# A change to a kernel

A Trainium2 kernel in raw Bass. Each change is traced through the code before it is run; then its result is given, and at the end why.

## The inputs

From the reference program:

~~~python
D_MODEL = 1024
BATCH = 1
SEQ = 512
DEPTH = 1
N_META = 16
D_MIX = 2 * D_MODEL
D_SSD = D_MIX // 2
SSD_HEAD_DIM = 64
SSD_HEADS = D_SSD // SSD_HEAD_DIM
SSD_GROUPS = 2
SSD_HEADS_PER_GROUP = SSD_HEADS // SSD_GROUPS
SSD_STATE = 128
SSD_CONV = 4
SSD_CHUNK = 256
D_XBC = D_SSD + 2 * SSD_GROUPS * SSD_STATE
D_S5 = D_MIX - D_SSD
S5_GROUP_WIDTH = 16
S5_GROUPS = D_S5 // S5_GROUP_WIDTH
S5_STATE = 64
D_FF = 4 * D_MODEL
D_IN_PROJ = D_SSD + D_XBC + SSD_HEADS + D_S5
NORM_EPS = 1e-5
DT_MIN = 0.001
DT_MAX = 0.1
_first_inputs = first_inputs
_narrow_inputs = first_inputs
DEPTH_2 = 2
CTX_LEN = 256
GRID_W = 64
CONV_DIM = 512
CONV_K = 31
NA_HEADS = 8
HEAD_DIM = 64
NA_DIM = NA_HEADS * HEAD_DIM
NA_KH_MAX = 8
NA_KW = 16
ROPE_THETA = 10000.0
FFN_DIM = 2816
FFN_CONV_K = 3
N_BRANCH = 2
EPS = 1e-6
GLU_END = 2 * CONV_DIM
QKV_END = GLU_END + 3 * NA_DIM
IN_DIM = QKV_END + N_BRANCH * D_MODEL
_drawn_inputs = setup_inputs
def setup_inputs(seed=0):
    out = dict(first_inputs(seed))
    for name, value in second_inputs(seed + 1).items():
        if name != "x":
            out[name + "_2"] = value
    return out
def setup_inputs(seed=0):
    import zlib
    import numpy as np
    out = dict(_drawn_inputs(seed))
    spreads = {}
    factors = {'lam_re': 6.675,
     'ctx_2': 2.748,
     'norm1_g_2': 8.0,
     'conv_dw_b_2': 8.0,
     'conv_ln_g_2': 8.0,
     'conv_ln_b_2': 8.0,
     'na_rpb_2': 8.0,
     'norm2_g_2': 6.392,
     'ffn_dw_b_2': 6.896,
     'final_norm_g_2': 2.837}
    for name, (base, spread) in spreads.items():
        noise = np.random.default_rng([zlib.crc32(name.encode()), seed]).standard_normal(out[name].shape)
        drawn = base * np.exp(spread * noise) if base else spread * noise
        out[name] = jnp.asarray(drawn.astype(out[name].dtype))
    for name, factor in factors.items():
        out[name] = (out[name] * factor).astype(out[name].dtype)
    return out
~~~

## The kernel

This version passes the check below. Parts that the changes do not touch are left out, as marked.

~~~python
import itertools
import math
import numpy as np
import concourse.bass as bass
import concourse.mybir as mybir
from concourse.alu_op_type import AluOpType as ALU
F32 = mybir.dt.float32
F32R = mybir.dt.float32r
ACT = mybir.ActivationFunctionType
AX = mybir.AxisListType
P = 128
DM = 1024
NT = DM // P
SEQ, N_META = 512, 16
TM = SEQ + N_META
HALF = TM // 2
SSD_HEADS, HEAD, STATE = 16, 64, 128
XBC_TILES = (DM + 4 * STATE) // P
CHUNK = 128
NCH = 5
FRONT = NCH * CHUNK - TM
S5_G, S5_H, S5_P = 64, 16, 64
LB = 8
NB = TM // LB
NB0 = N_META // LB
NPAIR = S5_G // 2
NBW = NB - 1
S5_KEPT = (2 * 16 + 2 * 9 + 2 * 8 + 1) * NPAIR
FF1 = 4 * DM
CTX = 256
CONV, KTAP = 512, 31
PADT = KTAP // 2
POOL_TAPS = 22
PHASES_DVE = 3
NH, DH = 8, 64
FF2_TILES = 22
CHUNKS2 = [(0, 8), (8, 8), (16, 6)]
GW, GH = 64, 8
NEG = -1e30
ROUND = 12582912.0
TWO_PI_HI, TWO_PI_LO = 6.28125, 2 * math.pi - 6.28125
R = 4
CREDIT = 4
U_U, U_DT, U_XBC, U_Z = 0, 8, 9, 21
U_OUT1, U_GLU, U_OUT2, U_FF = 29, 37, 53, 61
# ... lines 46 to 52 stand in the diff
N_LAYER = 20 + 24 + 8 + 16 + 8 + 16 + 8 + 12 + 8
N_WHOLE = 52
N_UNITS = N_B1 + N_WHOLE + 2 * N_LAYER + 8
WHOLE = (N_B1, N_B1 + N_WHOLE)
WIN_AT = [0, 1, 3, 4]
MIX = {2: (4, 0), 3: (5, 1)}
VEC = {}
def vec_layout():
    at = 0
    for name, n in ([("g_mix", 8), ("cw0", 12), ("cw1", 12), ("cw2", 12), ("cw3", 12), ("cb", 12),
                     ("dtb", 1), ("alog", 1), ("dskip", 8), ("g_ssd", 8), ("b_glu", 16), ("g_s5", 8),
                     ("g_mlp", 8), ("g_final", 8), ("gf2", 8), ("c", 16), ("eps5", 1), ("eps6", 1), ("halfpi", 1), ("one", 1)]
                    + [(f"{n}{l}", k) for l in range(2) for n, k in
                       (("bada", 48), ("n1", 8), ("n2", 8), ("dw", 4 * KTAP), ("dwb", 4), ("lng", 4), ("lnb", 4),
                        ("fw0", 44), ("fw1", 44), ("fw2", 44), ("fb", 44))]):
        VEC[name] = (at, n)
        at += n
    return at
NVEC = vec_layout()
CONST = {"ident": 0, "ones": 128, "ones512": 256, "tri": 384, "rot": 512, "cos": 640, "sin": 1152, "keep": 1664}
NCONST = 1664 + NCH * CHUNK
class Steps:
    def __init__(self, sem, names, first=0):
        self.sem, self.names, self.n = sem, names, len(names)
        self.first, self.taken = first, 0
    def part(self, passes):
        s = Steps(self.sem, self.names, self.taken)
        self.taken += passes
        return s
    def credit(self, eng):
        eng.nop().then_inc(self.sem, CREDIT * self.n)
    def past(self, step, i=0, back=0):
        return (i + (self.first + CREDIT - back)) * self.n + self.names.index(step) + 1
def build(nc, A, out, ud, yd, pd):
    base, K = 16640, 1024
    def at(name, shape, offset, dt=F32):
        assert base + offset + int(np.prod(shape[1:])) * 4 <= 229368, name
        return nc.alloc_sbuf_tensor_at(name, shape, dt, offset=base + offset, align_bytes=4)
    def sem(name):
        return nc.alloc_semaphore(name)
    def steps(name, *names):
        s = Steps(sem(name), names)
        every_steps.append(s)
# ... lines 96 to 176 left out
    def split_hi(act, g, i=0, rb=0):
        if g >= N_UNITS or whole(g):
            return
        s, rnd = slot(g, i, rb)
        act.wait_ge(landed[s], (raw_round(g, i, rb) + 1) * 16)
        act.wait_ge(unit_done[s], rnd + 1)
        act.activation(whi[:, s], wraw[:, s], ACT.Copy).then_inc(hi_done[s], 1)
# ... lines 184 to 194 left out
    def act_units(act, U, n, per=4):
        def body(i):
            for j in range(per):
                split_hi(act, U + j + R, i, per // R)
# ... lines 199 to 209 left out
    def pe_unit(pe, g, i, rb, xh, xl, T, nk=8, dual=False, wide=False, c0=0, more=None, half=None):
# ... lines 211 to 213 left out
        def product(w, x, kt, start, stop):
# ... lines 215 to 217 left out
            if more:
                last = second(pe, s, w, more[x is xl], kt, start, stop)
# ... lines 220 to 238 left out
    def pe_quad(pe, g, i, rb, xh, xl, T, nk=8, hi=None, lo=None, wide=False, c0=0, more=None, between=None, held=None, early=None):
        tail = nk - 2
        def product(j, w, x, kt, start=False, stop=False):
# ... lines 242 to 244 left out
            if more:
                last = second(pe, s, w, more[x is xl], kt, start, stop)
# ... lines 247 to 348 left out
    def norm_first_act(act):
        n = NORM["mix"]
        norm_root_act(act, n, TM, "eps5")
        for g in range(R - 1):
            split_hi(act, g)
        for kt in range(NT):
            norm_hi_act(act, n, kt, TM)
            if kt == 1:
                split_hi(act, R - 1)
# ... lines 358 to 503 left out
    def proj_act(act):
        for m in range(NT):
# ... lines 506 to 511 left out
            split_hi(act, U_U + m + R)
# ... lines 513 to 518 left out
        split_hi(act, U_DT + R)
# ... lines 520 to 527 left out
        for m in range(XBC_TILES):
# ... lines 529 to 534 left out
            split_hi(act, U_XBC + m + R)
# ... lines 536 to 538 left out
        for m in range(NT):
# ... lines 540 to 542 left out
            if m < R:
                split_hi(act, U_Z + m + R)
# ... lines 545 to 565 left out
            o = cac[:, j % 2]
            for k in range(3):
                ins = dve.scalar_tensor_tensor(o, cin[:, j % 2, k:k + TM], col(f"cw{k}", m), o, ALU.mult, ALU.add)
                if k < 2:
                    dve.drain()
            ins.then_inc(s_conv.sem, 1)
            dve.drain()
        for c in range(PHASES_DVE):
            s5_phases(dve, c)
    s_cs = sem("silu_c")
    ar = at("ar", [P, 512], O_C + 4 * CONST["keep"])
    s_ar = sem("ada_rows_zeroed")
    f_c, f_r = steps("ada_turned", "cols"), steps("ada_scalar", "rows", "ada")
    def ada_pe(pe, first, last):
        for u in range(first, last):
            j = u % 16
            s, rnd = ada_slot(u)
            if j == 0 and u > ADA_SSD:
                pe.wait_ge(f_r.sem, f_r.past("rows", u // 16 - 1))
            pe.wait_ge(ada_landed[s], (rnd + 1) * 16)
            w = wada[:, s].rearrange("p (k a) m -> p k (a m)", k=2)
            for h in range(2):
                kt, part = divmod(2 * j + h, 4)
                ins = pe.matmul(ps[32 * part:32 * part + 2, 3, :], cs[:, kt], w[:, h], start=kt == 0, stop=kt == 7)
            ins.then_inc(ada_used, 1)
    def ada_rows(act, a):
        act.wait_ge(ada_used, 16 * a + 16)
        act.wait_ge(f_c.sem, f_c.past("cols", a, 1))
        for part in range(4):
            h = slice(32 * part, 32 * part + 2)
            ins = act.activation(ar[h], ps[h, 3, :], ACT.Copy)
        ins.then_inc(f_r.sem, 1)
    def turned_bank(a):
        return 3 if a < ADA_SSD // 16 else 0
    def ada_cols(act, a):
        act.wait_ge(f_c.sem, f_c.past("cols", a))
        cols = ps[:, turned_bank(a), 0:32].rearrange("p (j a c) -> p a j c", j=4, a=4)
        act.activation(mod[:, :].rearrange("p l m c -> p (l m c)")[:, 32 * a:32 * a + 32].rearrange("p (a j c) -> p a j c", a=4, j=4),
                       cols, ACT.Copy).then_inc(f_r.sem, 1)
    def ada_turn(pe, a):
        pe.wait_ge(f_r.sem, f_r.past("rows", a))
        pe.wait_ge(f_r.sem, f_r.past("ada", a, 1))
        pick = ident.rearrange("p (a b) -> p a b", a=4)[:, :, 0:2]
# ... lines 609 to 615 stand in the diff
            b = colr(f"bada{l}", 48).unsqueeze(2).to_broadcast([P, 48, 2])
            dve.tensor_tensor(mod[:, l], mod[:, l], b, ALU.add)
        dve.drain()
        for l in range(2):
            for k, off in ((0, 8), (1, 32)):
                g = colr(f"n{k + 1}{l}", 8).unsqueeze(2).to_broadcast([P, 8, 2])
                dve.tensor_scalar(gm[:, l, k], mod[:, l, off:off + 8], 1.0, None, ALU.add)
                dve.drain()
                dve.tensor_tensor(gm[:, l, k], gm[:, l, k], g, ALU.mult)
        dve.drain()
    Y = at("Y", [P, NT, SEQ], O_HC)
    XS = O_HC + 16 * K
    xdt = at("xdt", [P, 16, HEAD], XS)
    xe = at("xe", [P, 16, HEAD], XS + 4096)
    btok = at("btok", [P, 2, STATE], XS + 8192)
    cbm = at("cbm", [P, 2, CHUNK], XS + 9216)
    st = at("st", [P, 2, 16, HEAD], XS + 10240)
    ce = at("ce", [P, 16, CHUNK], XS + 18432)
    eb = at("eb", [P, 16, CHUNK], XS + 26624)
    assert XS + 26624 == O_HH + K
    wd = at("wd", [P, 2, 16, CHUNK], O_H)
    d_pro, d_scal, d_exps = (steps("ssd_chunk_sums", "pro"), steps("ssd_scalars", "scal"), steps("ssd_decays", "exps"))
    d_xt, d_tb, d_bc, d_y, d_st = (steps("ssd_x_turned", "xt"), steps("ssd_b_turned", "tb"), steps("ssd_rows", "bc"),
                                   steps("ssd_y", "y"), steps("ssd_states", "st"))
    d_min, d_yv, d_xe, d_cb, d_wm, d_sv = (steps("ssd_clamped", "min"), steps("ssd_y_read", "yv"), steps("ssd_x_to_end", "xe"),
                                           steps("ssd_cb_masked", "cb"), steps("ssd_weights", "wm"), steps("ssd_state", "sv"))
    d_eb, d_w, d_bt, d_sd = (steps("ssd_growth", "eb"), steps("ssd_decayed", "w"), steps("ssd_b_kept", "bt"),
                             steps("ssd_state_decayed", "sd"))
    d_ce, d_gp, d_gd, d_sq = (steps("ssd_c_scaled", "ce"), steps("ssd_gated", "g"), steps("ssd_last_gated", "g"),
                              steps("ssd_squares", "sq"))
    d_ph, d_pp = sem("s5_phases_kept"), sem("s5_last_phases_kept")
    def chunk(c):
        return slice(c * CHUNK, (c + 1) * CHUNK)
    def heads_of(q):
        return slice(4 * q, 4 * q + 4)
    def group(g):
        return slice(8 * g, 8 * g + 8)
    def ssd_prologue_pe(pe):
        all_freed(pe, U_OUT1)
        pe.wait_ge(s_dtd.sem, s_dtd.past("dt"))
        for c in range(NCH):
            for k in range(2):
                pe.transpose(ps[:, 3, 64 + 32 * c + 16 * k:80 + 32 * c + 16 * k], ad[:, k, chunk(c)], ident[0:16, 0:16])
# ... lines 659 to 706 left out
    def ssd_pe(pe):
        ssd_prologue_pe(pe)
        ssd_turn_pe(pe, 0)
        for c in range(1, NCH):
            a = 16 * (c - 1)
            ada = lambda b, e: ada_pe(pe, a + b, a + e) if c < NCH - 1 else None
            ssd_rows_pe(pe, c, 0)
            ssd_rows_pe(pe, c, 1)
            if c > 1:
                ada_turn(pe, c - 2)
                ssd_y_pe(pe, c - 1, 0)
                pe.wait_ge(f_r.sem, f_r.past("ada", c - 2))
# ... lines 719 to 721 left out
            ada(0, 2)
            ssd_rows_pe(pe, c, 2)
            ada(2, 4)
# ... lines 725 to 727 left out
            ada(4, 8)
# ... lines 729 to 731 left out
            ada(8, 14)
            if c < NCH - 1:
                ssd_state_pe(pe, c)
            ada(14, 16)
# ... lines 736 to 764 left out
    def ssd_act(act):
# ... lines 766 to 769 left out
        for c in range(1, NCH):
            for g in range(2):
                ssd_grow_act(act, c, 2 * g)
                ssd_grow_act(act, c, 2 * g + 1)
                if c > 1 and g == 0:
                    ada_cols(act, c - 2)
# ... lines 776 to 779 left out
            if c < NCH - 1:
                ada_rows(act, c - 1)
            if c > 1:
                ssd_square_act(act, c - 1)
            if c == NCH - 1:
                act.wait_ge(ada_used, ADA_SSD)
                for g in range(U_OUT1, U_OUT1 + R):
                    split_hi(act, g)
# ... lines 788 to 890 left out
    def add_pe(pe, U, n, xh, xl, T, nk=8, hi=None, lo=None, more=None):
        pe_quad(pe, U, 0, 0, xh, xl, T, nk, hi=hi, lo=lo, more=more)
        loop(pe, n - 1, lambda i: [pe_unit(pe, U + R + j, i, 1, xh, xl, T, nk, more=more) for j in range(4)])
# ... lines 894 to 918 left out
    def add_norm_act(act, U, n, src, T):
        added = lambda e, kt: e.wait_ge(acc_free[(U + kt) % R], read_out(U + kt))
        root_ahead(act)
        for m in range(NT):
            split_hi(act, U + m + R)
# ... lines 924 to 975 left out
    f_tab, f_v, f_l = steps("s5_tables", "tab"), steps("s5_scan", "rot", "sp"), steps("s5_lo", "lo")
    f_hd, f_w, f_y = steps("s5_head", "bat", "k"), steps("s5_states", "w"), steps("s5_output", "y")
# ... lines 978 to 1081 left out
    def s5_load(sp, i):
        if i >= 3:
            sp.wait_ge(f_y.sem, f_y.past("y", i - 3))
        for k in range(LB):
            sp.dma_start(u3[i % 3][16 * k:16 * k + 16], ud[i].rearrange("(g h) (k c) -> k h g c", g=8, k=LB)[k]).then_inc(s_u3[i % 3], 16)
    def y_way(i):
        return 2 if i == NT - 1 else i % 2
    def s5_y_back(eng, i):
        eng.wait_ge(s_yw[y_way(i)], 128 * (1 if i == NT - 1 else i // 2 + 1))
        if i >= 2:
            eng.wait_ge(f_l.sem, f_l.past("lo", i - 2))
        eng.dma_start(yf[:, i % 2], yd[i % 2]).then_inc(s_yr[i], 16)
    def s5_tables(dve, i):
# ... lines 1095 to 1097 left out
                          d5[:, 8 * i:8 * i + 8].unsqueeze(2).to_broadcast([16, 8, 16]), ALU.mult)
        b = cab[:, i % 2]
        def product(o, n, x, w, neg):
            ta, tb, tc, td = (t[:, 0:4 * n * 16].rearrange("p (q k h) -> p q k h", q=4, k=n) for t in (t1, t2, t3, t4))
            xx = tuple(v.unsqueeze(2).to_broadcast([P, 4, n, 16]) for v in x)
            ww = tuple(v.rearrange("p k q -> p q k").unsqueeze(3).to_broadcast([P, 4, n, 16]) for v in w)
            dve.tensor_tensor(ta, xx[0], ww[0], ALU.mult)
            dve.tensor_tensor(tb, xx[1], ww[1], ALU.mult)
            dve.tensor_tensor(tc, xx[0], ww[1], ALU.mult)
            dve.tensor_tensor(td, xx[1], ww[0], ALU.mult)
            dve.drain()
            if neg:
                dve.wait_ge(f_y.sem, f_y.past("y", i, 2))
            dve.tensor_tensor(o[:, 0], ta, tb, ALU.subtract)
            if neg:
                ins = dve.scalar_tensor_tensor(o[:, 1].rearrange("p q k h -> p (q k h)"), tc.rearrange("p q k h -> p (q k h)"),
                                               -1.0, td.rearrange("p q k h -> p (q k h)"), ALU.mult, ALU.subtract)
            else:
                ins = dve.tensor_tensor(o[:, 1], tc, td, ALU.add)
            dve.drain()
            return ins
        product(ba, 8, (s5bar[:, 0, pr], s5bar[:, 1, pr]), (s5pwr[:, 0, :, pr], s5pwr[:, 1, :, pr]), False)
        product(b, 9, (cc5[:, 0, pr], cc5[:, 1, pr]), (s5pw[:, 0, :, pr], s5pw[:, 1, :, pr]), True).then_inc(f_tab.sem, 1)
    def s5_scan(dve, i):
        pr = slice(4 * i, 4 * i + 4)
        dve.wait_ge(f_w.sem, f_w.past("w", i))
        if i == 2 * PHASES_DVE:
            dve.wait_ge(d_pp, 1)
        n = 8 * NBW
        e = tuple(ej[:, r, pr].unsqueeze(1).to_broadcast([P, 2, 4, NBW]) for r in range(2))
        w = ps[:, 4:6, 0:4 * NBW].rearrange("p r (q c) -> p r q c", q=4)
        ta, tb = (t[:, 0:n].rearrange("p (r q c) -> p r q c", r=2, q=4) for t in (t1, t2))
        dve.tensor_tensor(ta, w, e[0], ALU.mult)
        dve.tensor_tensor(tb, w, e[1], ALU.mult).then_inc(f_v.sem, 1)
        dve.drain()
        dve.tensor_tensor(vv[:, 0], ta[:, 0], tb[:, 1], ALU.add)
        dve.tensor_tensor(vv[:, 1], ta[:, 1], tb[:, 0], ALU.subtract)
        dve.drain()
        dve.tensor_tensor_scan(sv[:, :].rearrange("p r q c -> p (r q c)"), dec[:, i % 2].rearrange("p r q c -> p (r q c)"),
                               vv[:, :].rearrange("p r q c -> p (r q c)"), 0.0, ALU.mult, ALU.add)
        dve.drain()
        ta, tb = (t[:, 0:8 * (NBW - 1)].rearrange("p (r q c) -> p r q c", r=2, q=4) for t in (t1, t2))
        e = tuple(ej[:, r, pr, 1:].unsqueeze(1).to_broadcast([P, 2, 4, NBW - 1]) for r in range(2))
        dve.tensor_tensor(ta, sv[:, :, :, 1:], e[0], ALU.mult)
        dve.tensor_tensor(tb, sv[:, :, :, 1:], e[1], ALU.mult)
        dve.drain()
        dve.tensor_tensor(spv[:, 0], ta[:, 0], tb[:, 1], ALU.subtract)
        dve.tensor_tensor(spv[:, 1], tb[:, 0], ta[:, 1], ALU.add).then_inc(f_v.sem, 1)
        dve.drain()
    def s5_lo(dve, i):
        dve.wait_ge(f_h.sem, f_h.past("hi", i))
        dve.tensor_tensor(hlo[:, i], yf[:, i % 2], hhi[:, i].bitcast(F32), ALU.subtract).then_inc(f_l.sem, 1)
    def s5_begin_dve(dve):
        dve.memset(dec[:, :, :, :, 0], 0.0)
        dve.memset(mt[:, :], 0.0).then_inc(s_m0, 1)
    def s5_dve(dve):
        for i in range(NT):
            s5_scan(dve, i)
            if i + 2 < NT:
                s5_tables(dve, i + 2)
            if i >= 2:
                s5_lo(dve, i - 2)
        s5_lo(dve, NT - 2)
# ... lines 1161 to 1167 stand in the diff
        last.then_inc(f_hd.sem, 1)
    def kernel_out(i, p, g):
        if g and i:
            return ps[0:16, 6 + p // 2, 256 + p % 2 * P:256 + (p % 2 + 1) * P]
        return ps[0:16, head_bank(i) + 2 + g, p * P:(p + 1) * P]
    def s5_k_pe(pe, i):
        pe.wait_ge(f_a.sem, f_a.past("kac", i, 1))
        if i >= 2:
            pe.wait_ge(f_g.sem, f_g.past("g", i - 2))
        def lags(p, r):
            for g in range(2):
                h = slice(64 * g, 64 * g + 64)
                last = pe.matmul(kernel_out(i, p, g), ba[h, r, p, LB - 1],
                                 cab[h, i % 2, r, p, 0:8].rearrange("p k h -> p (k h)"), start=r == 0, stop=r == 1)
            return last
        for p in range(4):
            lags(p, 0)
            for g in range(2):
                pe.matmul(kernel_out(i, p, g)[:, 0:16], ident[0:16, 0:16], dd[:, i % 2, 2 * p + g], start=False, stop=False)
            last = lags(p, 1)
        last.then_inc(f_hd.sem, 1)
    def s5_w_pe(pe, i):
        pe.wait_ge(f_a.sem, f_a.past("bat", i))
        pe.wait_ge(f_v.sem, f_v.past("rot", i, 1))
        pe.wait_ge(s_u3[i % 3], 128 * (i // 3 + 1))
        for p in range(4):
            for r in range(2):
                for g in range(2):
                    last = pe.matmul(ps[64 * g:64 * g + 64, 4 + r, p * NBW:(p + 1) * NBW],
                                     bat[:, r, p, 64 * g:64 * g + 64], u3[i % 3][:, 2 * p + g, 0:NBW], start=True, stop=True)
        last.then_inc(f_w.sem, 1)
    def s5_y_pe(pe, i, between):
        n = NBW - 1
        pe.wait_ge(f_v.sem, f_v.past("sp", i))
        pe.wait_ge(f_g.sem, f_g.past("g", i, 1))
        pe.wait_ge(f_a.sem, f_a.past("kac", min(i + 1, NT - 1)))
        for p in range(4):
            for r in range(2):
                for half in range(2):
                    for g in range(2):
                        h = slice(64 * g, 64 * g + 64)
                        pe.matmul(ps[64 * half:64 * half + 64, 6 + g, p * n:(p + 1) * n],
                                  cab[h, i % 2, r, p, 1 + 4 * half:5 + 4 * half].rearrange("p k h -> p (k h)"), spv[h, r, p],
                                  start=p == 0 and r == 0, stop=False)
        between()
        pe.wait_ge(f_d[i % 2], 128 * (i // 2 + 1))
        for p in range(4):
            for g in range(2):
                for half in range(2):
                    last = pe.matmul(ps[64 * half:64 * half + 64, 6 + g, p * n:(p + 1) * n],
                                     mt[:, i % 2, 2 * p + g, 64 * half:64 * half + 64], u3[i % 3][:, 2 * p + g, NB0:], start=False, stop=p == 3)
        last.then_inc(f_y.sem, 1)
    def s5_pe(pe):
        pe.wait_ge(s_m0, 1)
        s5_w_pe(pe, 0)
        all_freed(pe, U_GLU)
        s5_bat_pe(pe, 1)
        s5_k_pe(pe, 1)
        for i in range(NT):
# ... lines 1227 to 1238 stand in the diff
                s5_bat_pe(pe, i + 2)
                s5_k_pe(pe, i + 2)
            more(6, 8)
    def head_bank(i):
        return 0 if i else 4
    def s5_bat_act(act, i):
        b = head_bank(i)
        act.wait_ge(f_hd.sem, f_hd.past("bat", i))
        for r in range(2):
            act.activation(dec[:, i % 2, r, :, 1:], s5m8[:, 4 * i:4 * i + 4].unsqueeze(2).to_broadcast([P, 4, NBW - 1]), ACT.Copy)
        act.activation(bat[:, :], ps[:, b:b + 2].rearrange("p r (q m) -> p r q m", q=4), ACT.Copy).then_inc(f_a.sem, 1)
    def s5_kernel_act(act, i):
        b = head_bank(i)
        act.wait_ge(f_hd.sem, f_hd.past("k", i))
        if i >= 2:
            act.wait_ge(f_d[i % 2], 128 * (i // 2))
        k = ka[i % 2][:, :].rearrange("p (q g) k h -> p g q (k h)", g=2)
        if i:
            act.activation(k[:, 0], ps[0:16, b + 2].rearrange("p (q m) -> p q m", q=4), ACT.Copy)
            ins = act.activation(k[:, 1].rearrange("p (a q) m -> p a q m", a=2),
                                 ps[0:16, 6:8, 256:512].rearrange("p a (q m) -> p a q m", q=2), ACT.Copy)
        else:
            ins = act.activation(k, ps[0:16, b + 2:b + 4].rearrange("p g (q m) -> p g q m", q=4), ACT.Copy)
        ins.then_inc(f_a.sem, 1)
    def s5_move(act, i):
        act.wait_ge(f_a.sem, f_a.past("kac", i))
        for k in range(LB):
            act.dma_start(mt[16 * k:16 * k + 16, i % 2, :, 16 * k:],
                          ka[i % 2][:, :, 0:LB - k].rearrange("p g k h -> p g (k h)")).then_inc(f_d[i % 2], 16)
    def s5_hi(act, i):
        act.wait_ge(s_yr[i], 16)
        act.activation(hhi[:, i], yf[:, i % 2], ACT.Copy).then_inc(f_h.sem, 1)
    def s5_y_out(eng, i):
        eng.wait_ge(f_g.sem, f_g.past("g", i))
        if i >= 2:
            eng.wait_ge(s_yr[i - 2], 16)
        for k in range(LB):
            eng.dma_start(yd[i % 2].rearrange("(g h) (k c) -> k h g c", g=8, k=LB)[k], yk[16 * k:16 * k + 16, i % 2]).then_inc(s_yw[y_way(i)], 16)
    def s5_act(act):
        act.wait_ge(s_m0, 1)
        for i in range(2):
            s5_bat_act(act, i)
            s5_kernel_act(act, i)
            s5_move(act, i)
# ... lines 1283 to 1308 stand in the diff
    def glu_hi_pe(pe, kt):
        if kt == 1:
            pe.wait_ge(f_r.sem, f_r.past("ada", N_ADA // 16 - 1))
        pe.wait_ge(f_h.sem, f_h.past("hi", kt))
    def glu_act(act):
        act.wait_ge(f_l.sem, f_l.past("lo", NT - 1))
        n = NORM["s5"]
        out_done = lambda e, kt: e.wait_ge(acc_free[(U_GLU + 2 * kt) % R], read_out(U_GLU + 2 * kt))
        src = lambda kt: s5o[:, kt]
        for m in range(NT):
            g = U_GLU + 2 * m
            split_hi(act, g + R)
            s, rnd = slot(g + 1)
            act.wait_ge(unit_done[s], rnd + 2)
            act.wait_ge(acc_free[g % R], read_out(g, 0, 0, 1))
            act.activation(sgl[:, m % 2], ps[:, s, :], ACT.Sigmoid, bias=col("b_glu", m + 8)).then_inc(acc_free[s], 1)
            split_hi(act, g + 1 + R)
            if m:
                out_done(act, m - 1)
                raw_hi_act(act, n, m - 1, src, g1("g_s5"), xah)
                norm_square(act, n, m - 1, src, SEQ, out_done)
        out_done(act, NT - 1)
        raw_hi_act(act, n, NT - 1, src, g1("g_s5"), xah)
        norm_square(act, n, NT - 1, src, SEQ, out_done)
        norm_root_act(act, n, SEQ, "eps5")
    def glu_dve(dve):
        n, src = NORM["s5"], lambda kt: s5o[:, kt]
        for m in range(NT):
            g = U_GLU + 2 * m
            s, rnd = slot(g)
            dve.wait_ge(unit_done[s], rnd + 2)
            dve.wait_ge(acc_free[(g + 1) % R], read_out(g + 1))
            ins = dve.scalar_tensor_tensor(s5o[:, m].rearrange("p (c k) -> p k c", k=LB), ps[:, s, :].rearrange("p (k c) -> p k c", k=LB),
                                           col("b_glu", m), sgl[:, m % 2].rearrange("p (k c) -> p k c", k=LB), ALU.add, ALU.mult)
            ins.then_inc(acc_free[s], 1)
            if m:
                raw_lo_dve(dve, n, m - 1, src, g1("g_s5"), xah, xal)
                norm_add(dve, n, m - 1, SEQ)
        dve.drain()
        raw_lo_dve(dve, n, NT - 1, src, g1("g_s5"), xah, xal)
        norm_add(dve, n, NT - 1, SEQ)
        norm_rec_dve(dve, n, SEQ)
    def out2_act(act):
        n = NORM["mlp"]
        added = lambda e, kt: e.wait_ge(acc_free[(U_OUT2 + kt) % R], read_out(U_OUT2 + kt))
        for m in range(NT):
            split_hi(act, U_OUT2 + m + R)
# ... lines 1356 to 1410 left out
    def mlp_act(act, context):
        act.dma_start(resc[:, :], A["ctxT"]).then_inc(s_c, 16)
        first = NORM["c0a"]
        def chunk(c):
            for m in range(8):
# ... lines 1416 to 1418 left out
                split_hi(act, U_FF + m + R, c, 4)
# ... lines 1420 to 1423 left out
            if c is not LAST:
                for m in range(8):
                    split_hi(act, U_FF + 8 + m + R, c, 4)
# ... lines 1427 to 1429 left out
        for m in range(R):
            split_hi(act, N_B1 - 8 + m + R)
# ... lines 1432 to 1572 left out
    def kv_act(act, p, then):
# ... lines 1574 to 1576 left out
        for j in range(4):
# ... lines 1578 to 1582 left out
            split_hi(act, p.U + j + R)
        for j in range(4):
# ... lines 1585 to 1588 left out
            split_hi(act, g + R)
# ... lines 1590 to 1742 left out
    def evac_act(act, p, g):
# ... lines 1744 to 1763 left out
        split_hi(act, g + R)
# ... lines 1765 to 1792 left out
    def mix_act(act, p):
        T = p.T
        for m in range(4):
            g = p.U + 2 * m
            split_hi(act, g + R)
# ... lines 1798 to 1801 left out
            split_hi(act, g + 1 + R)
# ... lines 1803 to 1845 left out
    def post_dve(dve, p, i):
# ... lines 1847 to 1849 left out
        if k == 2:
            v = ps[:, 3, 0:p.T].rearrange("p (b d) -> p b d", d=P)
            if p.lat:
                dve.tensor_copy(vT[:, 0:2], v[:, 0:2])
                dve.tensor_copy(vT[:, 4:6], v[:, 2:4])
                for m_, (lo, hi) in MIX.items():
# ... lines 1856 to 1859 left out
        else:
# ... lines 1861 to 1867 left out
            else:
# ... lines 1869 to 1873 left out
                for m_, (lo, hi) in MIX.items():
# ... lines 1875 to 2091 left out
    def merge_act(act, p, then=None):
# ... lines 2093 to 2096 left out
        split_hi(act, p.U + 36 + R)
        for m in range(NT):
            if m + 1 < NT:
                split_hi(act, p.U + 37 + m + R)
# ... lines 2101 to 2130 left out
    def ffn_pe(pe, p, q):
        for U, D, t0, n in ffn_units(p):
            up = U if t0 else U + R
            more = (xchi, xclo) if q else None
# ... lines 2135 to 2139 left out
            loop(pe, (D - up) // R, lambda i: [pe_unit(pe, up + j, i, 1, xah, xal, p.T, more=more) for j in range(4)])
# ... lines 2141 to 2144 left out
            elif q:
                add_pe(pe, D, 2, h2hi, h2lo, p.T, n, more=(h2hi[:, :, SEQ:], h2lo[:, :, SEQ:]), **ready)
# ... lines 2147 to 2163 left out
    def last_down_pe(pe, D, nk, T, ready):
        c1 = passes[2]
        hi, lo = h2hi[:, :, SEQ:], h2lo[:, :, SEQ:]
        pe_quad(pe, D, 0, 0, h2hi, h2lo, T, nk, more=(hi, lo), **ready)
# ... lines 2168 to 2173 left out
    def last_down_act(act, D):
# ... lines 2175 to 2177 left out
        for j in range(R):
            split_hi(act, D + j + R)
# ... lines 2180 to 2186 left out
        split_hi(act, U_KV)
        norm_root_act(act, n, CTX, "eps6")
        for kt in range(NT):
            norm_hi_act(act, n, kt, CTX, c1.modv(0), (xkhi, xklo))
            if kt == 3:
                split_hi(act, U_KV + 1)
        split_hi(act, U_KV + 2)
        split_hi(act, U_KV + 3)
# ... lines 2195 to 2227 left out
    def out_latent_act(act, p, q):
# ... lines 2229 to 2231 left out
        for m in range(R):
            split_hi(act, p.U + 44 + m + R)
# ... lines 2234 to 2236 left out
        for m in range(NT):
            if m >= R:
                split_hi(act, p.U + 44 + m + R)
# ... lines 2240 to 2254 left out
    def ffn_act(act, p, q):
# ... lines 2256 to 2258 left out
        for U, D, t0, n in ffn_units(p):
# ... lines 2260 to 2262 left out
            for m in range(n):
                t, j = t0 + m, m % 2
                for k, name in enumerate("ag"):
# ... lines 2266 to 2275 left out
                    split_hi(act, g + R)
# ... lines 2277 to 2332 left out
    def out_context_act(act, p, then):
# ... lines 2334 to 2337 left out
        for m in range(R, NT):
            split_hi(act, p.U + 44 + m + R)
# ... lines 2340 to 2361 left out
    with nc.Block() as block:
        @block.sync
        def _(sp):
            sp.dma_start(pm[:, 0:3], A["s5_lam"]).then_inc(s_5in, 16)
            for h in range(4):
                sp.dma_start(xin[:, 2 * h:2 * h + 2], A["x0T"][:, 2 * h:2 * h + 2]).then_inc(s_in[h], 16)
            def load(g, row, i=0, rb=0):
                s = g % R
                if whole(g - R):
                    sp.wait_ge(unit_done[s], slot(g, i, rb)[1] + 1)
                elif g >= R:
                    sp.wait_ge(lo_done[s], freed_round(g, i, rb))
                sp.dma_start(wraw[:, s], A["stream"][row]).then_inc(landed[s], 16)
            def segment(g, row, n):
                loop(sp, n // R, lambda i: [load(g + j, i * R + (row + j), i, 1) for j in range(R)])
                for j in range(n - n % R, n):
                    load(g + j, row + j)
            sp.dma_start(vec[:, :], A["vecs"]).then_inc(s_cst, 16)
            for g in range(R):
                load(g, g)
            sp.dma_start(bin5[:, :], A["s5_bc"][:, 0:2]).then_inc(s_5b, 16)
            sp.dma_start(cst[:, 256:], A["consts"][:, 256:]).then_inc(s_more, 16)
            segment(R, R, U_OUT1 - R)
            sp.wait_ge(e_pv.sem, e_pv.past("kept"))
            sp.wait_ge(e_pa.sem, e_pa.past("mag"))
            sp.dma_start(pd, kept[:, :]).then_inc(s_kept, 16)
            segment(U_OUT1, U_OUT1, R)
            def unit_worked(sp, g):
                s, rnd = slot(g)
                sp.wait_ge(unit_done[s], rnd + 2)
            def load_ada(u):
                s, rnd = ada_slot(u)
                if u == ADA_SSD:
                    sp.wait_ge(ada_used, ADA_SSD)
                if u < RA:
                    unit_worked(sp, U_Z + R + (s - U_Z) % R)
                elif u < ADA_SSD or u >= ADA_SSD + RA:
                    sp.wait_ge(ada_used, u - RA + 1)
                else:
                    unit_worked(sp, U_OUT1 + R + (s - U_OUT1) % R)
                sp.dma_start(wada[:, s], A["w_ada"][u]).then_inc(ada_landed[s], 16)
            for u in range(ADA_SSD):
                load_ada(u)
            segment(U_OUT1 + R, U_OUT1 + R, R)
            sp.wait_ge(s_kept, 16)
            sp.wait_ge(n_lo.sem, n_lo.past("lo", 2 * NT - 1))
            sp.wait_ge(d_sq.sem, d_sq.past("sq", NCH - 2))
            sp.dma_start(ks[:, :], pd).then_inc(s_back, 16)
            sp.dma_start(cc5[:, :], A["s5_bc"][:, 2:4]).then_inc(s_5c, 16)
            sp.wait_ge(n_sum.sem, n_sum.past("sum", NORM["ssd"]))
            sp.dma_start(d5[:, :], A["s5_d"]).then_inc(s_5c, 16)
            for b in range(2):
                sp.wait_ge(s_uw[b], 16 * (NT // 2))
            for i in range(2):
                s5_load(sp, i)
            for i in range(NT):
                n = ADA_S5[i] if i + 1 < NT else 0
                for j in range(min(n, 4)):
                    load_ada(ADA_AT[i] + j)
                if i + 2 < NT:
# ... lines 2422 to 2429 stand in the diff
            segment(N_B1, N_B1, R)
            segment(N_B1 + R, N_B1 + R, N_WHOLE - R)
            segment(WHOLE[1], N_B1, R)
            segment(WHOLE[1] + R, N_B1 + R, N_LAYER - R)
            for j in range(8):
                load(U_KV + j, N_B1 + N_LAYER + 8 + 3 * (j % 4) + 1 + j // 4)
            segment(U_KV + 8, N_B1 + N_LAYER, N_LAYER)
            for kt in range(0, NT, 2):
                sp.wait_ge(n_fin.sem, n_fin.past("fin", NT + kt + 1))
                sp.dma_start(out[:, kt:kt + 2], res[:, kt:kt + 2]).then_inc(s_out, 16)
            sp.wait_ge(s_out, 16 * (NT // 2))
        @block.tensor
        def _(pe):
            pe.wait_ge(s_cst, 32)
            keep_busy(pe, 5, 4)
            norm_sums_pe(pe, NORM["mix"], TM)
            keep_busy(pe, 5, 1)
            norm_rows_pe(pe, NORM["mix"], TM)
            keep_busy(pe, 5, 3)
            proj_pe(pe)
            ssd_pe(pe)
            keep_busy(pe, 5, 4)
            raw_pe(pe, U_OUT1, "ssd", hhi, hlo, lambda: raw_sums_ssd(pe), lambda: s5_first_pe(pe))
            s5_pe(pe)
            add_pe(pe, U_GLU, 4, hhi, hlo, SEQ, hi=lambda pe, kt: glu_hi_pe(pe, kt),
                   lo=lambda pe, kt: pe.wait_ge(f_l.sem, f_l.past("lo", kt)))
            raw_pe(pe, U_OUT2, "s5", xah, xal, lambda: norm_sums_pe(pe, NORM["s5"], SEQ))
            keep_busy(pe, 5, 4)
            mlp_pe(pe)
            for p in passes:
                if p.key == "c1":
                    kv_pe(pe, p, passes[3])
                    continue
                mix_pe(pe, p)
                merge_pe(pe, p)
                if p.one:
                    pe_quad(pe, p.U + 44, 0, 0, m1, mlo, p.T, hi=lambda pe, kt: pe.wait_ge(p.m_w.sem, p.m_w.past("w", kt)))
                    norm_rows_pe(pe, passes[1].norm(0), SEQ)
                    for j in range(R):
                        pe_unit(pe, p.U + 48 + j, 0, 0, m1, mlo, p.T)
                elif p.l == 0:
                    out_latent_pe(pe, p, passes[0])
                    ffn_pe(pe, p, passes[0])
# ... lines 2473 to 2535 left out
            dve.wait_ge(s_5c, 32)
            s5_tables(dve, 0)
            for m in range(R, NT - 1):
                add_unit_dve(dve, U_OUT1 + m, 0, 0, m, res, SEQ, r=r)
            dve.drain()
            s5_tables(dve, 1)
            add_unit_dve(dve, U_OUT1 + NT - 1, 0, 0, NT - 1, res, SEQ, r=r)
            dve.drain()
            s5_dve(dve)
            ada_dve(dve)
            glu_dve(dve)
            out2_dve(dve)
            mlp_dve(dve, passes[0])
            for p in passes:
                if p.key == "c1":
                    kv_dve(dve, p, passes[3])
                    continue
                mix_dve(dve, p)
                merge_dve(dve, p, passes[1])
                if p.one:
                    out_context_dve(dve, p, passes[1])
                elif p.l == 0:
                    out_latent_dve(dve, p, passes[0])
                    ffn_dve(dve, p, passes[0])
                else:
                    add_norm_dve(dve, p.U + 44, p.norm(1), p.res, p.T, gate=p.modv(2))
                    norm_all("dve", p, 1)(dve)
                    ffn_dve(dve, p, None)
            norm_dve(dve, NORM["final2"], rsrc, SEQ, g1("gf2"), split=False)
        @block.gpsimd
        def _(pool):
            early = [e_pa, e_pv, n_acc, n_sq, n_sum]
            for s in early + [s for s in every_steps if s not in early]:
                s.credit(pool)
            for s in range(R):
                pool.nop().then_inc(unit_done[s], 1)
                pool.nop().then_inc(acc_free[s], 1)
            for g in range(R):
                split_lo(pool, g)
            pool_units(pool, U_U, 2)
            split_lo(pool, U_DT + R)
            pool_units(pool, U_XBC, 4)
            ssd_pool(pool)
# ... lines 2579 to 2585 stand in the diff
            for p in passes:
                if p.key == "c1":
                    pool_units(pool, p.U, 2)
                else:
                    mix_pool(pool, p)
                    if p.one:
                        for j in range(R):
                            split_lo(pool, WHOLE[1] + j)
                    else:
                        pool_units(pool, p.U + 36, 20 if p is passes[-1] else 21)
def consts():
    c = np.zeros((P, NCONST), np.float32)
    i = np.arange(P)
    c[:, CONST["ident"]:][:, :P] = np.eye(P)
    c[:, CONST["ones"]:][:, :P] = 1 / DM
    c[:, CONST["ones512"]:][:, :P] = 1 / CONV
    c[:, CONST["tri"]:][:, :P] = i[:, None] <= i[None, :]
    r = np.zeros((P, P))
    for m in range(P):
        if m % 32 < 16:
            r[m + 16, m] = -1
        else:
            r[m - 16, m] = 1
    c[:, CONST["rot"]:][:, :P] = r
    half = DH // 2
    inv = (np.float32(10000.0) ** (-np.arange(0, half, 2, dtype=np.float32) / half)).astype(np.float32)
    t = np.arange(SEQ)
    pos = np.where((i % DH < half)[:, None], (t // GW)[None], (t % GW)[None]).astype(np.float32)
    ang = (pos * inv[i % 16][:, None]).astype(np.float32)
    c[:, CONST["cos"]:][:, :SEQ] = np.cos(ang)
    c[:, CONST["sin"]:][:, :SEQ] = np.sin(ang)
    c[0:16, CONST["keep"]:] = np.arange(NCH * CHUNK) % CHUNK != 0
    return c
def tiles(w):
    k, m = w.shape
    return w.reshape(k // P, P, m // P, P).transpose(2, 1, 0, 3)
def rows_of_512(w):
    n, k, m = w.shape
    w = w.reshape(n, k // P, P, m // 2048, 4, 512).transpose(0, 3, 1, 4, 2, 5)
    return w.reshape(-1, 2, P, 512).transpose(0, 2, 1, 3).reshape(-1, P, 8, P)
def unit_stream(a):
    units = []
    def add(w):
# ... lines 2629 to 2709 left out
def window_bias(rpb):
    tile0 = [np.arange(16 * t, 16 * t + 16) for t in range(4)]
    stored = [tile0[0], tile0[1], None, None, tile0[2], tile0[3]]
    for m, (lo, hi) in MIX.items():
# ... lines 2714 to 2726 left out
def arrays_of(a):
    a = {k: np.asarray(v) for k, v in a.items()}
# ... lines 2729 to 2739 left out
    return {k: np.ascontiguousarray(v) for k, v in out.items()}
def kernel(**inputs):
# ... lines 2742 to 2745 left out
    A = {k: nc.dram_tensor(k, v.shape, F32, kind="ExternalInput").ap() for k, v in arrays.items()}
# ... lines 2747 to 2754 left out
~~~

## The check

Each version is built for the chip and then run in the instruction-level simulator with its race detector on. The run must end, and the outputs must be finite and agree with the reference within bounds. A version can fail by a data race, a semaphore race, a deadlock, NaN or inf, wrong values, a read of memory that it has not written, or a refusal by the build. The simulator fills memory that was never written with NaN and refuses most reads of bytes that still belong to an earlier tile.

## Change 1, to the kernel above

~~~diff
--- before.py
+++ after.py
@@ -46,7 +46,7 @@
 N_B1 = U_FF + 4 * 16
 N_ADA = 2 * 48
 ADA_SSD = 48
-ADA_S5 = [8, 8, 8, 8, 8, 8, 0]
+ADA_S5 = [6, 8, 8, 8, 8, 8, 2]
 ADA_AT = [ADA_SSD + sum(ADA_S5[:i]) for i in range(8)]
 assert ADA_AT[7] == N_ADA
 RA = 8
@@ -609,7 +609,7 @@
         for j in range(4):
             ins = pe.matmul(ps[:, turned_bank(a), 8 * j:8 * j + 8], ar[:, j * P:(j + 1) * P], pick, start=True, stop=True)
         ins.then_inc(f_c.sem, 1)
-    ADA_END = {1: 3, 3: 4, 5: 5}
+    ADA_END = {2: 3, 4: 4, 6: 5}
     def ada_dve(dve):
         dve.wait_ge(f_r.sem, f_r.past("ada", N_ADA // 16 - 1))
         for l in range(2):
@@ -1161,7 +1161,7 @@
         s5_lo(dve, NT - 1)
     def s5_bat_pe(pe, i):
         pe.wait_ge(f_tab.sem, f_tab.past("tab", i))
-        pe.wait_ge(f_r.sem, f_r.past("ada", max([a for k, a in ADA_END.items() if k <= i - 3], default=2)))
+        pe.wait_ge(f_r.sem, f_r.past("ada", max([a for k, a in ADA_END.items() if k <= i - 2], default=2)))
         for r in range(2):
             for p in range(4):
                 last = pe.transpose(ps[:, head_bank(i) + r, p * P:(p + 1) * P], ba[:, r, p].rearrange("p k h -> p (k h)"), ident)
@@ -1227,12 +1227,14 @@
             def more(b, e):
                 if i + 1 < NT:
                     ada_pe(pe, min(ADA_AT[i] + b, ADA_AT[i + 1]), min(ADA_AT[i] + e, ADA_AT[i + 1]))
-            if i - 1 in ADA_END:
+            more(0, 2)
+            if i == NT - 2:
+                s5_w_pe(pe, i + 1)
+            s5_y_pe(pe, i, lambda: more(2, 4))
+            if i in ADA_END:
                 pe.wait_ge(f_a.sem, f_a.past("bat", i + 1))
-                ada_turn(pe, ADA_END[i - 1])
-            more(0, 2)
-            s5_y_pe(pe, i, lambda: more(2, 4))
-            if i + 1 < NT:
+                ada_turn(pe, ADA_END[i])
+            if i < NT - 2:
                 s5_w_pe(pe, i + 1)
             more(4, 6)
             if i + 2 < NT:
@@ -1283,26 +1285,26 @@
         for i in range(NT):
             if i == NT - 1:
                 split_hi(act, U_GLU + 2)
-            if i - 1 in ADA_END:
-                ada_cols(act, ADA_END[i - 1])
+            if i in ADA_END:
+                ada_rows(act, ADA_END[i])
+            if i == NT - 2:
+                for g in range(U_GLU, U_GLU + 2):
+                    split_hi(act, g)
             act.wait_ge(f_y.sem, f_y.past("y", i))
             if i >= 2:
                 act.wait_ge(s_yw[i % 2], 128 * (i // 2))
             act.activation(yk[:, i % 2].rearrange("p (q g) c -> p g q c", g=2),
                            ps[:, 6:8, 0:4 * (NBW - 1)].rearrange("p g (q c) -> p g q c", q=4), ACT.Gelu).then_inc(f_g.sem, 1)
+            if i in ADA_END:
+                ada_cols(act, ADA_END[i])
             if i + 2 < NT:
                 s5_bat_act(act, i + 2)
                 s5_kernel_act(act, i + 2)
-                if i in ADA_END:
-                    ada_rows(act, ADA_END[i])
                 s5_move(act, i + 2)
             elif i == NT - 1:
                 split_hi(act, U_GLU + R - 1)
             if i:
                 s5_hi(act, i - 1)
-            if i == NT - 2:
-                for g in range(U_GLU, U_GLU + 2):
-                    split_hi(act, g)
         s5_hi(act, NT - 1)
     sgl = at("sgl", [P, 2, SEQ], SA + 16 * K)
     s5o = at("s5o", [P, NT, SEQ], SA)
@@ -2422,8 +2424,9 @@
                     s5_load(sp, i + 2)
                 for j in range(4, n):
                     load_ada(ADA_AT[i] + j)
-                if i == NT - 3:
+                if i == NT - 2:
                     segment(U_GLU, U_GLU, R)
+            s5_y_back(sp, NT - 2)
             s5_y_out(sp, NT - 1)
             s5_y_back(sp, NT - 1)
             segment(U_GLU + R, U_GLU + R, N_B1 - U_GLU - R)
@@ -2579,7 +2582,8 @@
             pool_units(pool, U_OUT1, 1)
             for i in range(NT - 1):
                 s5_y_out(pool, i)
-                s5_y_back(pool, i)
+                if i < NT - 2:
+                    s5_y_back(pool, i)
             for g in range(U_GLU, U_GLU + R):
                 split_lo(pool, g)
             pool_units(pool, U_GLU, (N_B1 - U_GLU) // R - 1)
~~~

### Trace

1. The hunks in order.
- `ADA_S5` becomes `[6, 8, 8, 8, 8, 8, 2]`. It moves the tail units of the ada matmuls (`wada` slots, PSUM bank 3, `ada_used`).
- `ADA_END` becomes `{2: 3, 4: 4, 6: 5}`.
- `s5_bat_pe` waits for `ada` with `k <= i - 2` (banks 0 and 1).
- `s5_pe`: `ada_turn` moves behind `s5_y_pe(i)`. `s5_w_pe(7)` moves ahead of `s5_y_pe(6)` (banks 4 and 5, `bat`, `u3`, `f_w`, and by consequence `spv`).
- `s5_act`: `ada_rows` and the two `split_hi(U_GLU..)` go before the GELU, `ada_cols` after it.
- Sync queue: `segment(U_GLU, U_GLU, R)` moves to i = 6, and `s5_y_back(sp, NT - 2)` is added.
- Pool: `s5_y_back(pool, 6)` is dropped.

2. Counts. `ADA_AT` is 48, 54, 62, 70, 78, 86, 94, 96, so `assert ADA_AT[7] == N_ADA` holds. Group 3 is units 48 to 63, and 62 and 63 come in `more(0, 2)` at i = 2. Group 4 ends with 78 and 79 at i = 4; group 5 ends with 94 and 95 at i = 6. `ADA_END` matches all three.

3. Can PE and ACT block each other over `rows`? At i = 2 `more(2, 4)` begins with u = 64, which waits `f_r.past("rows", 3)`. ACT runs `ada_rows(act, 3)` before `act.wait_ge(f_y.sem, f_y.past("y", 2))`. It needs `ada_used` 64, which units up to 63 supply, and `cols` of group 2, turned in the SSD phase. It therefore does not need y 2. The trip i = 4 with u = 80 is alike. At i = 6 no unit 96 exists. No cycle.

4. Loads on the sync queue. At i = 1 u = 57 waits `ada_used` 50, met by units 48 and 49 at PE's i = 0. u = 61 waits 54, met by unit 53 in `more(4, 6)` of i = 0. At i = 2 u = 65 waits 58 (unit 57, i = 1), and u = 69 waits 62 (unit 61, `more(6, 8)` of i = 1). At i = 6 u = 94 and 95 wait 87 and 88, that is units 86 and 87 of `more(0, 2)` at i = 5. `s5_load(7)` waits y 4 only. Nothing here waits forward.

5. Bank 0 of `ada_turn`. At i = 2 PE waits `f_a.past("bat", 3)`, so ACT has read `bat` 3 out of banks 0 and 1. `ada_turn(3)` then writes bank 0, and ACT reads it in `ada_cols` after GELU 2. `s5_bat_pe(4)` writes bank 0 next. Its wait takes k <= 2, so a = 3: `f_r.past("ada", 3)`. For i = 6 the filter gives k <= 4, a = 4. The pairs close. Group 5 is turned at i = 6 after `bat` 7. The next user of bank 0 is unit 40 of the GLU quad (40 % 4 = 0); its high half is split by ACT in trip 7, behind `ada_cols(5)`. PE's wait for that split is in lines left out, so this rests on `hi_done` serving as it does by name.

6. Do the GLU splits overwrite `wada`? `act.wait_ge(ada_used, ADA_SSD)` ahead of the OUT1 splits suggests that `wada` shares the split weight slots; the allocation is left out. At i = 6 ACT runs `ada_rows(5)` first, with `ada_used` at 96, then `split_hi` of 37 and 38. Pool's `split_lo` follows `s5_y_out(pool, 6)`, which waits g 6, an ACT increment after that same wait. Either way the slots are read out. The landing of units 37 and 38 hangs on the sync queue's i = 6, which step 4 frees.

7. The moved y 6 read-back. `s5_y_back(sp, 6)` waits `s_yw[0]` at 128 * 4 = 512, reached by outputs 0, 2, 4 and 6, and `lo` 4. Sync then issues `s5_y_out(7)`, which waits `s_yr[5]`, raised by pool's `s5_y_back(5)`. ACT's `s5_hi(6)` at i = 7 comes after GELU 7, so the output of 7 does not wait on it. It closes.

8. Now `s5_w_pe(7)` before `s5_y_pe(6)`. Its own operands: `bat` 7 was evacuated by ACT at its i = 5 and is waited through `f_a`. `u3[1]` needs 128 * 3 = 384, the third load into that slot. Banks 4 and 5 are waited with `f_v.past("rot", 7, 1)`, that is rot 6, whose increment sits on the second DVE read of `w`. Operands and bank are ordered.

9. What did the old order also protect? `s5_scan` begins with `dve.wait_ge(f_w.sem, f_w.past("w", i))` and ends by writing `spv[:, 0]` and `spv[:, 1]`. `s5_y_pe(i)` reads `spv[h, r, p]` as moving operand. Neither access has an index in i, so every trip uses the same bytes. Is there a wait in the scan for PE's reads of the previous trip?

10. The scan's printed waits are `f_w` and, only for i == 6, `d_pp`. The guard was `f_w` alone: with `s5_w_pe(i + 1)` issued after `s5_y_pe(i)`, its last matmul finished after the reads of `spv`, since the Trainium skill (TensorE page) states that matmuls start and end in program order. For i = 0 to 5 this still holds, as `if i < NT - 2: s5_w_pe(pe, i + 1)` stays behind `s5_y_pe`.

11. For i = 6 it does not. PE order is now `more(0, 2)`, `s5_w_pe(7)` with its `f_w` increment, then `s5_y_pe(6)`, whose first 32 matmuls read `spv`. DVE after scan 6: `i + 2 < NT` is false, so there are no tables and no `f_y` wait from them; then `s5_lo(4)`, which waits `f_h` hi 4, raised by ACT in trip 5; then `s5_scan(7)`. That one waits only for w 7, which can be met before PE begins y 6.

12. Does some other edge hold DVE back? sp 6 comes before `s5_y_pe(6)`, which orders the write of trip 6 before the read, not the read before the write of trip 7. `f_y` y 6 is awaited by ACT's GELU, and DVE takes nothing from g 6 before scan 7: hi 4 depends on the read-back of output 4. The drains order DVE with itself. Hence `dve.tensor_tensor(spv[:, 0], ...)` of trip 7 and the PE reads of `spv` in y 6 are unordered. PE may further be held in `s5_y_pe(6)` by g 5 and kac 7 while DVE runs on.

13. Weighing. Deadlock, bank 0, weight slots and read-backs close in steps 3 to 7. The write-after-read on `spv` between scan 7 and y 6 has no edge on any schedule, so a detector of unordered accesses should report it even if the several DVE operations ahead of the write let PE usually finish first. Wrong values would only follow on an unlucky timing. The forecast is a data race on `spv` in SBUF.

Verdict before the run: it fails with a data race (chance of passing: 5 in 100).

### Result

The version failed with a data race.

~~~text
RaceCondition: Single-core race (core 0)
WRITE(spv_114) without proper synchronization with prior op READ(spv_114) which is PE instruction #2609, but this WRITE is only synchronized with PE instructions through #2606.
Prior Instruction I-3336 :  PE Matmult out=[dt.float32@ps_set+265216:[[4096, 64], [1, 64]]] in=[dt.float32@spv_114_set:[[512, 64], [1, 64]], dt.float32@cab_109_set+80:[[2304, 64], [1, 64]]] start_tensor_calc=True stop_tensor_calc=False tile_size=(64, 64) tile_position=(0, 64) 
Current Instruction I-18079 : DVE TensorTensor out=[dt.float32@spv_114_set:[[512, 128], [1, 256]]] in=[dt.float32@t1_116_set:[[576, 128], [1, 256]], dt.float32@t2_117_set+256:[[576, 128], [1, 256]]] op=AluOpType.subtract 
~~~

## Trying a fix

Steps 11 and 12 found it: PE #2609 is a `spv` read of `s5_y_pe(6)`, I-18079 the `spv[:, 0]` write of `s5_scan(7)`, ordered only through #2606, likely the last matmul of `s5_w_pe(7)`. The repair is a DVE wait for the previous `y` before that write.

~~~diff
--- before.py
+++ after.py
@@ -1142,4 +1142,5 @@
         dve.tensor_tensor(tb, sv[:, :, :, 1:], e[1], ALU.mult)
         dve.drain()
+        dve.wait_ge(f_y.sem, f_y.past("y", i, 1))
         dve.tensor_tensor(spv[:, 0], ta[:, 0], tb[:, 1], ALU.subtract)
         dve.tensor_tensor(spv[:, 1], tb[:, 0], ta[:, 1], ALU.add).then_inc(f_v.sem, 1)
~~~

The `y` increment sits on the last matmul of `s5_y_pe(i - 1)`, after all its `spv` reads, so both writes of scan i follow them. At i = 0 the target is 4, which the pool credit supplies. No cycle appears: y 6 needs sp 6, g 5, kac 7 and the `mt` moves, none of which comes from scan 7. The remaining risk is a hidden second race in the left-out slot sharing of the weights; it looks small. Chance of passing: 88 in 100.

The patched version passed the check.

The run confirms that the wait removes the reported race and that no other fault shows in the simulator; the patched version was not run on a chip. It cures the fault. Only scan 7 gains an order: for scans 1 to 6 the tables of the preceding trip already waited for that `y`. Given up is only the overlap of the two `spv` writes of scan 7 with the `mt` matmuls that end `s5_y_pe(6)` and do not read `spv`; their overlap with its `spv` reads was the fault. The change's moves all stay.

## Why change 1 failed

The deciding rule comes from the code: a buffer that another engine reads may be rewritten only behind a signal that follows the last read of the rewritten bytes. Before the change, the `f_w` increment of w 7 stood behind y 6 on PE and so served as that signal for scan 7.

The Trainium skill (architecture) calls unsynced concurrent access to the same memory a real hazard, so a chip is exposed too; whether the timing actually collides was not run.

The trace in hindsight. Steps 9 to 12 decided it, apart from the two sentences below.

Step 12 is false in "PE may further be held in `s5_y_pe(6)` by g 5 and kac 7 while DVE runs on". Before scan 7, `s5_lo(4)` waits hi 4, and ACT issues that in trip 5 after GELU 5 (g 5) and `s5_kernel_act(7)`; the Trainium skill gives ACT a strict FIFO. Both counts are met by then. The race does not need that hold.

Step 10 is too broad in "The guard was `f_w` alone". In trips 0 to 5 `s5_dve` runs `s5_tables(dve, i + 2)` between scan i and scan i + 1, and its `dve.wait_ge(f_y.sem, f_y.past("y", i, 2))` there waits for y of trip i. Scans 1 to 6 therefore had a second guard; only scan 7, which no tables precede in trip 6, relied on `f_w` alone.

Step 5 (the wait on unit 40) and step 6 (`wada` sharing slots) rested on left-out lines. The pass of the patched version, which keeps these moves, settles for the simulator the doubts of steps 3 to 7.

To carry over. When instructions that signal a semaphore are moved ahead of others on the same in-order queue, list which consumers used that semaphore as proof that the overtaken accesses were done, above all for a buffer with no trip index such as `spv`.
